# A change to a kernel

A Trainium2 kernel in raw Bass. Each change is traced through the code before it is run; then its result is given, and at the end why.

## The inputs

From the reference program:

~~~python
D_MODEL = 1024
BATCH = 1
SEQ = 512
DEPTH = 2
DEC_BATCH = 8
DEC_SEQ = 8
PAST_LEN = 256
PAGE_SIZE = 128
N_MIXERS = 2
N_A_LAYERS = (DEPTH + 1) // 2
N_B_LAYERS = DEPTH // 2
A_HEADS = 8
A_KDIM = 128
A_VDIM = 256
A_QK_WIDTH = A_HEADS * A_KDIM
A_V_WIDTH = A_HEADS * A_VDIM
A_CHUNK = 32
B_GROUPS = ((128, 1), (512, 4), (2048, 16))
B_HEADS_PER_GROUP = 4
B_HEAD_DIM = 128
B_N_HEADS = len(B_GROUPS) * B_HEADS_PER_GROUP
B_WIDTH = B_N_HEADS * B_HEAD_DIM
B_QBLOCK = 128
ROPE_THETA = 10000.0
EPS = 1e-6
kernel_name = 'hgrn2_dilated_swa_adaln_decode_step'
_drawn_inputs = setup_inputs
def setup_inputs(seed: int = 0) -> dict:
    key = jax.random.key(seed)
    ks = jax.random.split(key, 24)
    nrm = jax.random.normal
    f32 = jnp.float32
    Hg, hd = B_HEADS_PER_GROUP, B_HEAD_DIM
    return {
        'x_prompt': nrm(ks[0], (BATCH, SEQ, D_MODEL), f32),
        'x_sample': nrm(ks[1], (DEC_BATCH, DEC_SEQ, D_MODEL), f32),
        'state_hgrn': 0.5 * nrm(ks[2], (N_A_LAYERS, DEC_BATCH, A_HEADS, A_KDIM, A_VDIM), f32),
        'cache_kv_w128': nrm(ks[3], (N_B_LAYERS, DEC_BATCH, min(128, PAST_LEN), 2, Hg, hd), f32),
        'cache_kv_w512': nrm(ks[4], (N_B_LAYERS, DEC_BATCH, min(512, PAST_LEN), 2, Hg, hd), f32),
        'cache_kv_w2048': nrm(ks[5], (N_B_LAYERS, DEC_BATCH, min(2048, PAST_LEN), 2, Hg, hd), f32),
        'c_prompt': nrm(ks[6], (BATCH, D_MODEL), f32),
        'c_sample': nrm(ks[7], (DEC_BATCH, D_MODEL), f32),
        'norm_w': 1.0 + 0.01 * nrm(ks[8], (DEPTH, D_MODEL), f32),
        'ada_w': 0.5 * D_MODEL ** -0.5 * nrm(ks[9], (DEPTH, D_MODEL, 3 * D_MODEL), f32),
        'ada_b': 0.01 * nrm(ks[10], (DEPTH, 3 * D_MODEL), f32),
        'a_lower_bounds': 0.1 * nrm(ks[11], (DEPTH, A_QK_WIDTH), f32),
        'a_w_in': D_MODEL ** -0.5 * nrm(ks[12], (N_A_LAYERS, D_MODEL, 2 * A_QK_WIDTH + 2 * A_V_WIDTH), f32),
        'a_b_f': 0.1 * nrm(ks[13], (N_A_LAYERS, A_QK_WIDTH), f32),
        'a_g_norm_w': 1.0 + 0.01 * nrm(ks[14], (N_A_LAYERS, A_VDIM), f32),
        'a_w_out': A_V_WIDTH ** -0.5 * nrm(ks[15], (N_A_LAYERS, A_V_WIDTH, D_MODEL), f32),
        'b_w_in': D_MODEL ** -0.5 * nrm(ks[16], (N_B_LAYERS, D_MODEL, 4 * B_WIDTH), f32),
        'b_q_norm_w': 1.0 + 0.01 * nrm(ks[17], (N_B_LAYERS, B_HEAD_DIM), f32),
        'b_k_norm_w': 1.0 + 0.01 * nrm(ks[18], (N_B_LAYERS, B_HEAD_DIM), f32),
        'b_w_out': B_WIDTH ** -0.5 * nrm(ks[19], (N_B_LAYERS, B_WIDTH, D_MODEL), f32),
    }
def setup_inputs(seed=0):
    import zlib
    import numpy as np
    out = dict(_drawn_inputs(seed))
    spreads = {}
    factors = {'cache_kv_w128': 5.913,
     'cache_kv_w512': 8.0,
     'cache_kv_w2048': 8.0,
     'norm_w': 5.781,
     'a_g_norm_w': 8.0,
     'b_q_norm_w': 8.0,
     'b_k_norm_w': 8.0,
     'a_b_f': 3.167}
    for name, (base, spread) in spreads.items():
        noise = np.random.default_rng([zlib.crc32(name.encode()), seed]).standard_normal(out[name].shape)
        drawn = base * np.exp(spread * noise) if base else spread * noise
        out[name] = __import__('jax').numpy.asarray(drawn.astype(out[name].dtype))
    for name, factor in factors.items():
        out[name] = (out[name] * factor).astype(out[name].dtype)
    return out
~~~

## The kernel

This version passes the check below. Parts that the changes do not touch are left out, as marked.

~~~python
from contextlib import ExitStack
import numpy as np
import concourse.bass as bass
from concourse import mybir
F32 = mybir.dt.float32
F32R = mybir.dt.float32r
U8 = mybir.dt.uint8
ALU = mybir.AluOpType
ACT = mybir.ActivationFunctionType
AX_X = mybir.AxisListType.X
P = 128
D = 1024
KD = D // P
TP = 512
DB, DS = 8, 8
TS = DB * DS
T = TP + TS
HT = T // 2
HP = TP // 2
HS = HP + TS
NC_ = DB + 1
# ... lines 22 to 25 left out
CH = TP // P
LEVELS = (1, 2, 4, 8, 16, 32, 64)
MASKED = 5
BL = 32
NB = CH + 1
XS = 8
BH, BHD = 12, 128
BW = BH * BHD
GH = 4
# ... lines 35 to 40 left out
KVS = 5
TICKETS = 6
def perm(ap):
    return ap.rearrange("p (i q r) -> p r q i", q=4, r=4)
def quarters(ap):
    return ap.rearrange("p (r q i) -> p r q i", r=4, q=4)
# ... lines 47 to 95 left out
        self.eng, self.sem, self.n = eng, sem, 0
# ... lines 97 to 100 left out
def program(nc, I, O):
    with ExitStack() as ctx:
        def sb(name, shape, dt=F32, stack=ctx):
            return stack.enter_context(nc.sbuf_tensor(name, shape, dt))
        def sem(name):
            return ctx.enter_context(nc.semaphore(name))
# ... lines 107 to 113 left out
        oz_low = sb("oz_low", [P, 2 * AH, T], F32R, stack=in_place)
        in_place.close()
        oz = sb("oz", [P, 2 * AH, T])
        ident = sb("ident", [P, P])
        ones = sb("ones", [P, P])
        eps = sb("eps", [P, 1])
        ada = sb("ada", [P, 2, 3 * KD, NC_])
# ... lines 121 to 131 left out
        PJ = ctx.enter_context(nc.psum_tensor("PJ", [P, 4, 512], F32))
        X = ctx.enter_context(nc.psum_tensor("X", [P, 4, 512], F32))
# ... lines 134 to 141 left out
        raw_split = sem("raw_split")
        raw_used = sem("raw_used")
        hi_done = sem("hi_done")
        pj_ready = sem("pj_ready")
        pj_read = [sem("pj_read0"), sem("pj_read1")]
# ... lines 147 to 182 left out
        parked1, unparked1, y_t, y_read = (sem(x) for x in "parked1 unparked1 y_t y_read".split())
        y_out = [sem("y_out0"), sem("y_out1")]
# ... lines 185 to 207 left out
        split_no = {}
# ... lines 209 to 251 left out
        OUT1 = ATT0 + 12 * GH
# ... lines 253 to 271 left out
        def parts_of(key):
            i = split_no[key][0] % SPLITS
            nk, width = stream[index[key]][2:4]
            return [w[:, i, 0:nk * width].rearrange("p (k c) -> p k c", k=nk) for w in (w_hi, w_lo)]
# ... lines 276 to 299 left out
        def begin(t):
            if t >= 2:
                wait_read(nc.tensor, t - 2)
            return t % 2
# ... lines 304 to 307 left out
        def project_T(t, key, ks=range(KD), cut=HT):
            nc.tensor.wait_ge(raw_split, split_no[key][0] + 1)
            s = begin(t) if 0 in ks else t % 2
            wh, wl = parts_of(key)
# ... lines 312 to 319 left out
        def row_passes(tile, k, wh, wl):
            rows = slice(tile * P, tile * P + P)
# ... lines 322 to 427 left out
        def norm_square(eng, xT, sq, k):
            if k >= 2:
                eng.wait_ge(sq_sum, 3 + k - 1)
            slot = min(k, 1)
            pairs = ((quarters(sq[:, slot, 0:TP]), perm(xT[:, k, 0:TP])), (sq[:, slot, TP:T], xT[:, k, TP:T]))
            for out, x in pairs:
                if eng is nc.scalar:
                    ins = eng.activation(out, x, ACT.Square)
                else:
                    ins = eng.tensor_tensor(out, x, x, ALU.mult)
# ... lines 438 to 463 left out
        def amplify(m):
            dve = nc.vector
            seqs = lambda ap: ap.rearrange("p (b t) -> p b t", b=DB)
# ... lines 467 to 470 left out
        def second_norm_dve(dve, chain):
# ... lines 472 to 497 left out
            for low_seqs in (h_lo[:, :, TP:T], h_hi[:, :, T:T + TS]):
                ins = dve.tensor_tensor(low_seqs, xa[:, :, TP:T], h_hi[:, :, TP:T].bitcast(F32), ALU.subtract)
# ... lines 500 to 502 left out
        def first_norm_pe(n):
# ... lines 504 to 508 left out
            slot = (0, 2, 0, 2, 3)[n]
# ... lines 510 to 512 left out
        def first_pe(pe):
            pe.wait_ge(s_x[0], 32)
            for k in range(KD):
# ... lines 516 to 519 left out
                rows, seqs = x_turned(k)
# ... lines 521 to 554 left out
        def first_tickets(pe, k):
            pe.wait_ge(n_hx, k + 1)
            pe.wait_ge(n_lo, k + 1)
            for t in range(2):
                pe.wait_ge(raw_split, t + 1)
                wh, wl = parts_of(("w", 0, t))
# ... lines 561 to 593 left out
        def first_dve(dve, chain):
# ... lines 595 to 612 left out
            for k in range(KD):
                dve.wait_ge(x_t, k + 1)
                rows, seqs = x_turned(k)
# ... lines 616 to 714 left out
        def pool_scan(pool, h):
# ... lines 716 to 718 left out
            seqs = lambda ap: ap[:, TP:T].rearrange("p (n t) -> p n t", t=DS)
            nc.gpsimd.tensor_tensor(qz[:, b, :, 0:DS], seqs(qe[:, b]), seqs(q_[:, b]), ALU.mult).then_inc(qe_done, 1)
            nc.gpsimd.tensor_tensor(qe[:, b, 0:TP], qe[:, b, 0:TP], q_[:, b, 0:TP], ALU.mult).then_inc(qe_done, 1)
        def dve_level(dve, h, i):
# ... lines 723 to 730 left out
            else:
                if h >= 1:
                    dve.wait_ge(kt_ready, h)
                seqs = lambda ap: ap[:, TP:T].unsqueeze(1).to_broadcast([P, 2, TS])
# ... lines 735 to 737 left out
        def act_step(act, chain, h):
# ... lines 739 to 745 left out
            def z_sigmoid(h, j):
                act.wait_ge(pj_ready, ticket_w(h, 4 + j) + 1)
# ... lines 748 to 753 left out
            if new:
# ... lines 755 to 757 left out
                act.wait_ge(pj_ready, ticket_w(h, 0) + 1)
# ... lines 759 to 774 left out
            if h == AH:
# ... lines 776 to 778 left out
                for i in (6, 7):
                    for s0_, s1_, t0_, t1_ in level_blocks(i):
                        ins = act.activation(at[s0_:s1_, :, t0_:t1_], wide_at(i)[s0_:s1_], ACT.Copy)
                ins.then_inc(at_done, 1)
            if h > AH:
                oz_hi(14, 16)
            if new:
                act.wait_ge(pj_ready, ticket_w(h, 1) + 1)
                if h >= 1:
                    act.wait_ge(b_done, h)
                act.activation(halves(fg[:]), pj(1), ACT.Sigmoid, bias=bf[:, h:h + 1]).then_inc(pj_read[1], 1)
# ... lines 790 to 796 left out
                act.wait_ge(pj_ready, ticket_w(h, 2) + 1)
                act.activation(v_[:, b, 0:CH, :].rearrange("p c v -> p (c v)"),
                               PJ[:, 0:2, :].rearrange("p e n -> p (e n)"), ACT.Copy).then_inc(pj_read[0], 1)
            if scan:
                act.wait_ge(kt_ready, g + 1)
                act.activation(kr[:].rearrange("p c k -> p (c k)"), X[:, 3, :], ACT.Copy).then_inc(kr_done, 1)
                if new:
                    level_exps(4, 5)
                if h == AH:
                    act.wait_ge(up_ready, g + 1)
                    act.wait_ge(sp_out, 16 * g)
                    act.activation(sc[:, 0], X[:, 0, 0:ADV], ACT.Copy).then_inc(at_done, 1)
                act.wait_ge(orow_ready, g + 1)
                act.activation(orow[:], X[:, 2, 0:ADV], ACT.Copy).then_inc(orow_done, 1)
# ... lines 811 to 813 left out
                act.activation(os_[:], X[:, 2, 384:512].rearrange("p (j t) -> p j t", j=2), ACT.Copy).then_inc(os_done, 1)
            if new:
                level_exps(5 if scan else 6, XS)
            if new:
                act.wait_ge(pj_ready, ticket_w(h, 3) + 1)
# ... lines 819 to 821 left out
                if h < AH - 1:
                    act.wait_ge(raw_used, 4 + 4 * h)
                    act.activation(adr[:], PJ[:, 3, :], ACT.Copy).then_inc(adr_done, 1)
# ... lines 825 to 833 left out
            if h == AH:
                act.wait_ge(gram_read, 3 * g + 2)
                for q in range(4):
                    r = slice(BL * q, BL * q + BL)
                    ins = act.activation(at[r, :, r], atd[r, 0:CH], ACT.Copy)
                ins.then_inc(at_done, 1)
                oz_hi(12, 14)
            if scan:
                act.wait_ge(up_read, g + 1)
                act.dma_start(O["hgrn_prompt"][0, 0, g], sc[:, CH - 1, :]).then_inc(sp_out, 16)
                act.wait_ge(ub_read, g + 1)
                act.dma_start(O["hgrn_sample"][0, :, g].rearrange("b k v -> k b v"), s0[:, g % 2]).then_inc(s0_out[g % 2], 16)
# ... lines 846 to 852 left out
        def dve_gram(dve, chain, g, group):
# ... lines 854 to 856 left out
            if group < 2:
                for i in range(max(3 * group, 1), 3 * group + 3):
                    n = NB if i <= 3 else CH
                    ins = dve.copy_predicated(atd[:, 0:n], lev[:, i - 1, :].unsqueeze(1).to_broadcast([P, n, BL]),
# ... lines 861 to 863 left out
            else:
# ... lines 865 to 870 left out
                for x in range(2):
                    r = slice(BL * x, BL * x + BL)
                    ins = dve.tensor_copy(atz[r, x], atd[r, CH])
                for i in (6, 7) if g < AH - 1 else ():
                    for s0_, s1_, t0_, t1_ in level_blocks(i):
                        ins = dve.tensor_copy(at[s0_:s1_, :, t0_:t1_], wide_at(i)[s0_:s1_])
            ins.then_inc(gram_read, 1)
            dve.wait_ge(gram_read, 3 * g + group + 1)
        def dve_sub(dve, h, i):
# ... lines 880 to 889 left out
            else:
                for ap, o, n in ((b_[:, 0:TP], d[:, 0:TP], P), (b_[:, TP:T], d[:, TP:T], DS)):
                    bb, oo = (y.rearrange("p (c t) -> p c t", t=n) for y in (ap, o))
                    ins = dve.tensor_tensor(oo, bb[:, :, n - 1:n].to_broadcast([P, bb.shape[1], n]), bb, ALU.subtract)
                ins.then_inc(sub_done, 1)
        def dve_step(dve, chain, h):
# ... lines 896 to 903 left out
            def z_gate(h, j):
                dve.wait_ge(z_sig, 2 * h + j + 1)
                dve.tensor_tensor(halves(oz[:, 2 * h + j, :]), pj(j), halves(oz[:, 2 * h + j, :]),
                                  ALU.mult).then_inc(pj_read[j], 1)
            if new:
                dve.wait_ge(q_sig, h + 1)
                dve.tensor_tensor(halves(q_[:, b]), pj(0), halves(q_[:, b]), ALU.mult).then_inc(pj_read[0], 1)
# ... lines 911 to 928 left out
            if new:
# ... lines 930 to 934 left out
                dve.tensor_scalar(k_[:, b], fg[:], -1.0, 1.0, ALU.mult, ALU.add).then_inc(k_done, 1)
# ... lines 936 to 940 left out
            def masked_keys():
# ... lines 942 to 944 left out
                dve.tensor_tensor(kz[:], X[:, bank, c0:c0 + P].unsqueeze(1).to_broadcast(kz_in),
                                  seqm[:].unsqueeze(2).to_broadcast(kz_in), ALU.mult).then_inc(kz_done, 1)
            gram()
            if new:
                dve.wait_ge(g_done, h + 1)
                dve.tensor_tensor_scan(b_[:], reset[:], fg[:], 0.0, ALU.mult, ALU.add).then_inc(b_done, 1)
                dve.wait_ge(b_done, h + 1)
                for i in range(8):
# ... lines 953 to 959 left out
                    if i == 1:
                        dve.wait_ge(eb_done, h + 1)
                        dve.tensor_copy(dl[:, b, 0:CH], qe[:, b, P - 1:TP:P])
                        dve.tensor_copy(dl[:, b, CH:], qe[:, b, TP + DS - 1:T:DS]).then_inc(dl_done, 1)
# ... lines 964 to 970 left out
            if scan:
# ... lines 972 to 978 left out
                for c in range(1, CH):
                    ins = dve.scalar_tensor_tensor(out=sc[:, c], in0=sc[:, c - 1], scalar=dl[:, gb, c:c + 1],
# ... lines 981 to 984 left out
                ins.then_inc(up_read, 1)
# ... lines 986 to 995 left out
            def new_states(banks, done):
                dve.wait_ge(ua_ready, g + 1)
                for r in banks:
                    for m in range(2):
                        n = r % 2 * 4 + r // 2 * 2 + m
                        ins = dve.scalar_tensor_tensor(out=s0[:, gb, n], in0=s0[:, gb, n],
# ... lines 1002 to 1004 left out
                ins.then_inc(done, 1)
# ... lines 1006 to 1015 left out
        def dve_residual(dve, chain, layer, t, m, xT, yg):
            s = t % 2
            dve.wait_ge(pj_ready, t + 1)
            gate = ada[:, layer, 2 * KD + m, 0:1]
            y, ys, x = PJ[:, 2 * s:2 * s + 2, 0:HP], PJ[:, 2 * s + 1, HP:HS], xT[:, m, 0:TP]
            pairs = [(y, halves(x))]
            if layer:
                y = y.rearrange("p e (r q i) -> p e r q i", r=2, q=4)
                pairs = [(y[:, r // 2, r % 2], perm(x)[:, r]) for r in range(4)]
            for y, x in pairs:
                dve.scalar_tensor_tensor(out=x, in0=y, scalar=gate, in1=x, op0=ALU.mult, op1=ALU.add)
            seqs = lambda ap: ap.rearrange("p (b t) -> p b t", b=DB)
            chain(dve.tensor_tensor(seqs(yg[:, s]), seqs(ys),
                                    ada[:, layer, 2 * KD + m, 1:].unsqueeze(2).to_broadcast([P, DB, DS]), ALU.mult))
            dve.tensor_tensor(xT[:, m, TP:T], xT[:, m, TP:T], yg[:, s], ALU.add).then_inc(pj_read[s], 1)
# ... lines 1031 to 1068 left out
        def pe_turn_seq_keys(pe, g):
# ... lines 1070 to 1074 left out
            pe.transpose(X[:, bank, c0:c0 + P], kh[:, TP:T + TS], ident[:]).then_inc(kt_ready, 1)
# ... lines 1076 to 1111 left out
        def pe_new_states(pe, g):
            for m in range(2):
                for r in range(4):
                    rows = slice(32 * r, 32 * r + 32)
# ... lines 1116 to 1221 left out
        def pe_out(pe, name, m, blocks):
            layer, nk = (0, 8) if name == "out0" else (1, 6)
            t = (OUT0, OUT1)[layer] + m
            for n in blocks:
                if n % nk == 0:
                    pe.wait_ge(raw_split, split_no[(name, m, n // nk)][0] + 1)
                if n == 0:
                    begin(t)
                if m == 0:
                    pe.wait_ge(ol_done, 2 * AH * layer + n + 1)
                wh, wl = parts_of((name, m, n // nk))
                blk = n if layer == 0 else n % 3 * GH + n // 3
                lo = oz_low[:, blk, :]
                for i, (a, b) in enumerate(((wh, o_hi(n)), (wh, lo), (wl, o_hi(n)))):
                    for e, (x, z) in enumerate(((0, HP), (HP, T))):
                        last = pe.matmul(PJ[:, 2 * (t % 2) + e, 0:z - x], a[:, n % nk, :], b[:, x:z],
# ... lines 1238 to 1240 left out
            if blocks and blocks[-1] == 2 * nk - 1:
                last.then_inc(pj_ready, 1)
        def o_hi(n):
            return h_flat[n // 8][:, n % 8 * T:(n % 8 + 1) * T]
        def oz_hi(n0, n1):
            act = nc.scalar
            act.wait_ge(pj_ready, OUT0)
            for n in range(n0, n1):
                act.wait_ge(fin_done, n + 1)
                act.activation(o_hi(n), oz[:, n, :], ACT.Copy).then_inc(oh_done, 1)
        def oz_lo(n0, n1):
            for n in range(n0, n1):
                nc.vector.wait_ge(oh_done, n + 1)
                nc.vector.tensor_tensor(oz_low[:, n, :], oz[:, n, :], o_hi(n).bitcast(F32),
# ... lines 1255 to 1264 left out
        tail = oz[:].rearrange("p a b -> p (a b)")[:, BH * T:]
        tail_at = [0]
        def in_tail(*shape):
# ... lines 1268 to 1270 left out
            assert tail_at[0] <= (2 * AH - BH) * T
# ... lines 1272 to 1279 left out
        rows = sb("rows", [P, 2, CH + 1, 2, BHD], stack=st2)
# ... lines 1281 to 1287 left out
        kvc = sb("kvc", [P, KVS, DB, BHD], stack=st2)
        kcT = sb("kcT", [P, DB, P], stack=st2)
        pz = sb("pz", [P, 4, DB, 32], stack=st2)
# ... lines 1291 to 1295 left out
        qs = in_tail(DB, 32)
# ... lines 1297 to 1325 left out
        masks_raw = p0_all
        n0, n12 = 2 * P, 2 * P
        masks = ((m0, masks_raw[:, 0:n0], I["c_mask0"]),
                 (m12[:].rearrange("p g k -> p (g k)"), masks_raw[:, n0:n0 + n12], I["c_mask12"]),
                 (ms_, masks_raw[:, n0 + n12:n0 + n12 + MS], I["c_masks"]))
        xpark1 = nc.dram_tensor("xpark1", (P, KD * T), F32, kind="Internal").ap()
        st3 = ExitStack()
# ... lines 1333 to 1338 stand in the diff
        TILE_AT = (0, TP - 320, TP - 192, TP)
        SEG = (0, 192, 512, MS)
        GROUP_OF = (0, 1, 1, 2)
        kv_total, kv_count = [], [0] * KVS
        def kv_tile(j, i):
            return (8 * j + i) % KVS
        def kv_load(sp, j, i):
# ... lines 1346 to 1352 left out
            slot = m % KVS
            src = I[CACHES[n]][0, :, :, side, j, :].rearrange("b k c -> k b c")
            if n == 3:
                parts = [(kvc[16 * x:16 * x + 16, slot], src[x:PAST:16]) for x in range(DS)]
            else:
                k0 = P * (n == 2)
                parts = [(kvc[:, slot], src[k0:k0 + P])]
            for dst, ap in parts:
                sp.dma_start(dst, ap).then_inc(kv_in[slot], 16)
        def kv_value(j, i):
            m = 8 * j + i
            return 16 * sum(DS if x % 4 == 3 else 1 for x in range(m % KVS, m + 1, KVS))
        def store_rows(sp, side, g, j, tiles, done):
            name = ("kv128", "kv512", "kv2048")[g]
            out = O[name + "_prompt"][0, 0, :, side, j, :]
# ... lines 1368 to 1371 left out
            out = O[name + "_sample"][0, :, :, side, j, :].rearrange("b t c -> (b t) c")
            sp.dma_start(out, tiles[0:TS, CH, :]).then_inc(done, 16)
        def store_k(sp, j, g):
            w = 3 * j + g
            sp.wait_ge(rows_done, 3 * w + 3)
            store_rows(sp, 0, g, j, rows[:, w % 2, :, 1, :], k_out[w % 2])
        def store_v(sp, j):
            sp.wait_ge(v0_done, j + 1)
            sp.wait_ge(pj_read[1], (ticket_a(j, 7)) // 2 + 1)
            sp.dma_start(O["kv128_prompt"][0, 0, :, 1, j, :], vr[:, 0, CH - 1, :]).then_inc(v_out, 16)
            sp.dma_start(O["kv128_sample"][0, :, :, 1, j, :].rearrange("b t c -> (b t) c"), vr[0:TS, 0, CH, :]).then_inc(v_out, 16)
            for g in (1, 2):
                store_rows(sp, 1, g, j, vr[:, g], v_out)
        after = {}
        def at_piece(key, ahead, what, *args):
            after.setdefault(index[key] + ahead, []).append((what, args))
        for j in range(GH):
# ... lines 1389 to 1394 left out
            for i in range(5, 8):
                at_piece(("a", j, 11), min(i - 2, 5) if j < GH - 1 else 3, kv_load, j, i)
            if j < GH - 1:
# ... lines 1398 to 1401 left out
        def chunk_in(j, g, c):
# ... lines 1403 to 1405 left out
            elif j == 0 and g == 0:
                out = PJ[:, 2 * c:2 * c + 2, 0:256]
            else:
                out = PJ[:, bank, :].rearrange("p (t f) -> p t f", t=2)
            return out.rearrange("p t (s c) -> p t s c", s=2)
        def seq_rows(j, g):
            return X[:, 2, 0:256] if j == 0 and g == 0 else PJ[:, 2, 0:256]
        def rope_act(act, chain, j, g, c):
# ... lines 1414 to 1417 left out
            else:
                act.wait_ge(pj_ready, ticket_a(j, 2 * g + c // 2) + 1)
# ... lines 1420 to 1428 left out
            for x in range(2 * n):
                ins = act.activation(sq_[0:p, x * BHD:(x + 1) * BHD],
                                     chunk_in(j, g, c)[:, x // 2, x % 2, :], ACT.Square,
                                     accum_out=ssum[0:p, u % 2, x:x + 1])
            chain(ins)
# ... lines 1434 to 1436 left out
        def rope_dve(dve, chain, j, g, c):
# ... lines 1438 to 1445 left out
            done = (a_xn, pj_read[0], seq_xn)[c]
            dve.tensor_tensor(xn, chunk_in(j, g, c), rr[0:p, u % 2, 0:2 * n].rearrange("p (t s) -> p t s", t=n)
                              .unsqueeze(3).to_broadcast([p, n, 2, BHD]), ALU.mult).then_inc(done, 1)
# ... lines 1449 to 1452 left out
            dst = rows[0:p, w % 2, t0:t0 + n]
            dve.tensor_tensor(dst, xn, tcos[0:p, t0:t0 + n], ALU.mult).then_inc(a_cos, 1)
            dve.wait_ge(a_cos, u + 1)
        def wait_xn(eng, j, g, c):
            if c == 1:
                wait_read(eng, ticket_a(j, 2 * g))
            else:
                eng.wait_ge(a_xn if c == 0 else seq_xn, 3 * j + g + 1)
        def rope_pool(pool, j, g, c):
# ... lines 1462 to 1475 left out
            nc.gpsimd.tensor_tensor(out, out, ra[0:p, 0:n * 256], ALU.add).then_inc(rows_done, 1)
        def rows_k(pe, j, t, tile, kk, first):
            key = ("a", j, t + kk)
            pe.wait_ge(raw_split, split_no[key][0] + 1)
# ... lines 1480 to 1495 left out
        def pe_first_rows(pe):
# ... lines 1497 to 1508 left out
            for k in range(KD):
                if k == 3:
                    turn_late_ada(pe)
                if k % 4 == 0:
                    pe.wait_ge(raw_split, split_no[("a", 0, k // 4)][0] + 1)
# ... lines 1514 to 1525 left out
            last.then_inc(pj_ready, 1)
# ... lines 1527 to 1532 left out
            last.then_inc(pj_ready, 1)
        def pe_rows_23s(pe, j, t):
# ... lines 1535 to 1541 left out
            for tile in (3, 4):
                rows_k(pe, j, t, tile, 1, False).then_inc(pj_ready, 1)
        def pe_v0_rows(pe, j):
# ... lines 1545 to 1548 left out
            pe.transpose(X[:, 1, 0:P], vt0[:, TP:TP + P], ident[:]).then_inc(v0_t, 1)
# ... lines 1550 to 1783 left out
        def act_attention(act, chain, j):
            a, old = j - 1, j > 0
            def qkt(g):
# ... lines 1787 to 1795 left out
                act.activation(qkT[:, g, :, TP:T], X[:, 2, 0:2 * P].rearrange("p (s t) -> p s t", s=2)[:, :, 0:TS],
                               ACT.Copy).then_inc(qkt_read, 1)
            def rows_out(a):
                act.wait_ge(vc_used, a + 1)
                act.activation(prow.rearrange("p g c -> p (g c)"), X[:, 2, 0:3 * P], ACT.Copy).then_inc(prow_done, 1)
            def pt_out(a, i):
# ... lines 1802 to 1805 left out
                act.activation(pt_flat[:, x0:x0 + (2 * TP if i else 7 * P)],
                               X[:, 0:2, :].rearrange("p e n -> p (e n)")[:, 0:(2 * TP if i else 7 * P)],
                               ACT.Copy).then_inc(pt_read, 1)
            def kt(n):
# ... lines 1810 to 1812 left out
                act.activation(kcT[:].rearrange("p (e b) k -> p e (b k)", e=2), X[:, 0:2, :], ACT.Copy).then_inc(kc_read, 1)
            def exps(g):
                act.wait_ge(s_max, 3 * j + g + 1)
                for r in range(CH):
# ... lines 1817 to 1820 left out
                    ins = act.activation(x, x, ACT.Exp, scale=SCALE, bias=low, accum_out=total)
                ins.then_inc(s_exp, 1)
# ... lines 1823 to 1827 left out
            def z_sigmoid(k):
                act.wait_ge(pj_ready, ticket_a(j, k) + 1)
                act.activation(halves(oz[:, (k - 9) * GH + j, :]), pj(k), ACT.Sigmoid).then_inc(za_sig, 1)
            def vt0_out():
                act.wait_ge(pj_ready, ticket_a(j, 8) + 1)
# ... lines 1833 to 1837 left out
                act.activation(vt0[:, TP:T], PJ[:, 1, HP:HS], ACT.Copy).then_inc(pj_read[0], 1)
            def v0_out():
                act.wait_ge(v0_t, j + 1)
                act.activation(vr[:, 0, 0:CH, :], X[:, 0, :].rearrange("p (t c) -> p t c", c=P), ACT.Copy)
                act.activation(vr[0:TS, 0, CH, :], X[0:TS, 1, 0:P], ACT.Copy).then_inc(v0_done, 1)
# ... lines 1843 to 1848 left out
            def pts_out(a):
# ... lines 1850 to 1852 left out
                act.activation(pts[0:TS], X[0:TS, 2, 4 * TS:7 * TS].rearrange("p (n t) -> p n t", n=3),
                               ACT.Copy).then_inc(pts_read, 1)
            def o1_hi(n0, n1):
                for n in range(n0, n1):
                    act.wait_ge(pj_ready, OUT1)
                    act.wait_ge(o_read, n + 1)
                    act.wait_ge(os1_read, n // 3 + 1)
                    act.activation(o_hi(n), oz[:, n % 3 * GH + n // 3, :], ACT.Copy).then_inc(oh_done, 1)
            for k in range(12 if j < GH - 1 else 8):
# ... lines 1862 to 1865 left out
                elif 7 <= k <= 8:
                    if k == 7:
# ... lines 1868 to 1871 left out
                        act.wait_ge(pj_ready, ticket_a(j, 6) + 1)
                        for g in range(2):
                            ins = act.activation(vr[:, 1 + g, 0:CH, :], PJ[:, 0:2, :].rearrange(
                                "p e (t g c) -> p g (e t) c", g=2, c=P)[:, g], ACT.Copy)
                        ins.then_inc(pj_read[0], 1)
                        act.wait_ge(pj_ready, ticket_a(j, 7) + 1)
# ... lines 1878 to 1947 left out
        def dve_attention(dve, chain, j):
            a, old = j - 1, j > 0
            def mask(g):
# ... lines 1951 to 1954 left out
                if g == 0:
                    for t0, t1, c0 in ((0, 1, P), (1, CH, 0)):
                        ins = dve.scalar_tensor_tensor(
# ... lines 1958 to 1960 left out
                else:
                    x = p12[:, g - 1]
                    parts = ((nm[:, g], x),)
                    ins = dve.scalar_tensor_tensor(
                        out=x, in0=m12[:, g - 1, :].unsqueeze(1).to_broadcast([P, CH, P]), scalar=NEG,
                        in1=X[:, 1 + g, :].rearrange("p (r k) -> p r k", k=P), op0=ALU.mult, op1=ALU.add)
                ins.then_inc(s_mask, 1)
                dve.wait_ge(s_mask, 3 * j + g + 1)
                for low, x in parts:
                    ins = dve.tensor_reduce(out=low, in_=x, axis=AX_X, op=ALU.max, negate=True)
# ... lines 1971 to 1973 left out
            def mask_s(jj, g):
# ... lines 1975 to 1980 left out
                dve.scalar_tensor_tensor(out=x, in0=ms_[:, c0:c1], scalar=NEG, in1=s_rows(g),
                                         op0=ALU.mult, op1=ALU.add).then_inc(ss_mask, 1)
# ... lines 1983 to 1985 left out
            def weigh(n, nmx, w, low, n_max, maxes, done):
# ... lines 1987 to 1989 left out
                dve.tensor_tensor(w, low.unsqueeze(1).to_broadcast([n, 3, low.shape[1]]), nmx, ALU.subtract).then_inc(done, 1)
# ... lines 1991 to 2002 left out
            def z_gate(k):
                dve.wait_ge(za_sig, 3 * j + k - 8)
                z = halves(oz[:, (k - 9) * GH + j, :])
                dve.tensor_tensor(z, pj(k), z, ALU.mult).then_inc(pj_read[k % 2], 1)
                wait_read(dve, ticket_a(j, k))
            def scale_p():
# ... lines 2009 to 2011 left out
                dve.tensor_tensor(swap_z[:, 0:4 * CH].rearrange("p (t r) -> p t r", t=CH), of_t.unsqueeze(2).to_broadcast([P, CH, 4]),
                                  cx[:, 0].unsqueeze(1).to_broadcast([P, CH, 4]), ALU.mult).then_inc(swap_in, 1)
                dve.tensor_tensor(p12[:], p12[:], cx[:, 1:3].unsqueeze(3).to_broadcast([P, 2, CH, P]),
                                  ALU.mult).then_inc(p_scaled, 1)
            def stats_in():
# ... lines 2017 to 2020 left out
                dve.tensor_tensor(swap_z[:].rearrange("p (r x) -> p r x", r=4),
                                  nat.rearrange("p s t -> p (s t)").unsqueeze(1).to_broadcast(shape),
                                  of_r.unsqueeze(2).to_broadcast(shape), ALU.mult).then_inc(swap_in, 1)
            def stats_out():
# ... lines 2025 to 2027 left out
                dve.tensor_tensor(picked, X[:, 2, 384:384 + 8 * CH].rearrange("p (x t) -> p x t", t=CH),
                                  of_t.unsqueeze(1).to_broadcast(shape), ALU.mult).then_inc(swap_read, 1)
# ... lines 2030 to 2032 left out
            def scale_p0(a):
# ... lines 2034 to 2036 left out
                dve.tensor_tensor(picked, X[:, 0, 384:384 + 4 * CH].rearrange("p (t r) -> p t r", t=CH),
                                  of_r.unsqueeze(1).to_broadcast(shape), ALU.mult).then_inc(swap_read, 1)
                dve.wait_ge(swap_read, 2 * a + 2)
                chain(dve.tensor_reduce(out=cx0, in_=picked, axis=AX_X, op=ALU.add))
                for t0, t1, c0 in ((0, 1, P), (1, CH, 0)):
                    x = p0[:, t0:t1, c0:]
                    ins = dve.tensor_tensor(x, x, cx0[:, t0:t1].unsqueeze(2).to_broadcast([P, t1 - t0, 2 * P - c0]), ALU.mult)
                ins.then_inc(p_scaled, 1)
# ... lines 2045 to 2047 left out
            def seq_scale(a):
# ... lines 2049 to 2051 left out
                for g in range(3):
                    x = ps_[:, SEG[g]:SEG[g + 1]]
                    ins = dve.tensor_scalar(x, x, cxs[:, g:g + 1], None, ALU.mult)
                ins.then_inc(ps_scaled, 1)
            def gate_seqs(a):
                dve.wait_ge(os_turned, a + 1)
                z = oz[:, a:BH:GH, TP:T]
                dve.tensor_tensor(z, z, X[:, 2, 0:3 * TS].rearrange("p (g t) -> p g t", g=3),
                                  ALU.mult).then_inc(os1_read, 1)
            def o1_lo(n0, n1):
                for n in range(n0, n1):
                    dve.wait_ge(oh_done, 2 * AH + n + 1)
                    blk = n % 3 * GH + n // 3
                    dve.tensor_tensor(oz_low[:, blk, :], oz[:, blk, :], o_hi(n).bitcast(F32),
                                      ALU.subtract).then_inc(ol_done, 1)
            for k in range(12 if j < GH - 1 else 8):
# ... lines 2068 to 2077 left out
                elif k == 7:
                    add_halves(AH + 4 * j + 3, PJ[:, 2, 0:256], seq_sum, vr[0:TS, 1:3, CH, :])
# ... lines 2080 to 2116 left out
            if j == GH - 1:
# ... lines 2118 to 2124 left out
                split_lo(("out1", 0, 0))
# ... lines 2126 to 2129 left out
                split_lo(("out1", 0, 1))
# ... lines 2131 to 2136 left out
                split_lo(("out1", 1, 0))
# ... lines 2138 to 2144 left out
                o1_lo(6, BH)
        def attention_tables(dve, chain):
# ... lines 2147 to 2149 left out
            for s in range(2):
                for x in range(2):
                    w, w2 = (qkw[:, s, y * h:(y + 1) * h].unsqueeze(1).to_broadcast([P, CH + 1, h]) for y in (x, 1 - x))
# ... lines 2153 to 2165 left out
        def pe_y(pe, m):
            wait_read(pe, OUT1 + m)
            if m >= 2:
                pe.wait_ge(y_read, m - 1)
            bank = 2 * (m % 2)
            for t in range(CH):
                pe.transpose(X[:, bank, t * P:(t + 1) * P], xT2[:, m, t * P:(t + 1) * P], ident[:])
            pe.transpose(X[:, bank + 1, 0:P], xT2[:, m, T - P:T], ident[:]).then_inc(y_t, 1)
        def act_y(act, m):
            act.wait_ge(y_t, m + 1)
            bank = 2 * (m % 2)
            if m >= 2:
                act.wait_ge(y_out[m % 2], 32 * (m // 2))
            act.activation(yr[:, m % 2, 0:CH, :], X[:, bank, :].rearrange("p (t f) -> p t f", t=CH), ACT.Copy)
            act.activation(yr[TS:P, m % 2, CH, :], X[TS:P, bank + 1, 0:P], ACT.Copy).then_inc(y_read, 1)
        def store_y(act, m):
            act.wait_ge(y_read, m + 1)
            f = slice(m * P, (m + 1) * P)
            act.dma_start(O["y_prompt"][0, :, f].rearrange("(t p) f -> p t f", p=P),
# ... lines 2185 to 2190 stand in the diff
            x_tiles = I["x_prompt"][0].rearrange("(t p) f -> p t f", p=P)
            sp.dma_start(ident[:], I["c_ident"]).then_inc(s_ident, 16)
            sp.dma_start(x_row[:, 0:CH, 0:D // 2], x_tiles[:, :, 0:D // 2]).then_inc(s_x[0], 16)
            sp.dma_start(x_row[0:TS, CH, :], I["x_sample"].rearrange("b t f -> (b t) f")).then_inc(s_x[0], 16)
            sp.dma_start(x_row[:, 0:CH, D // 2:D], x_tiles[:, :, D // 2:D]).then_inc(s_x[1], 16)
            def first_ada_in(c):
                for q in range(4):
                    sp.dma_start(pre[:, 4 * c + q, :].rearrange("p (k c) -> p k c", k=2),
                                 cols(adaw[0], 2 * q, 2, c * 512, 512)).then_inc(pre_in[c], 16)
            first_ada_in(0)
            for n, (key, src, nk, width, freed) in enumerate(stream):
# ... lines 2202 to 2244 left out
                    wait_read(sp, OUT0 + 7)
                    sp.dma_start(xpark1, xT1[:].rearrange("p k t -> p (k t)")).then_inc(parked1, 16)
                for what, args in after.get(n, ()):
                    what(sp, *args)
                if key == ("out1", 1, 1):
                    sp.wait_ge(os1_read, GH)
                    sp.wait_ge(k_out[0], 80 * 6)
# ... lines 2252 to 2259 stand in the diff
            nc.gpsimd.memset(eps[:], EPS).then_inc(ones_done, 1)
            nc.gpsimd.memset(scT[:], 0.0).then_inc(ones_done, 1)
            for n in range(3):
                s = n % 2 * 2
                pool.wait_ge(n_sq, 2 * n + 2)
                nc.gpsimd.tensor_tensor(nsq[:, s], nsq[:, s], nsq[:, s + 1], ALU.add).then_inc(sq_sum, 1)
            pool.wait_ge(n_ms, 5)
# ... lines 2267 to 2269 left out
            nc.gpsimd.tensor_tensor(twice[:], ident[:, 0:TS], ident[:, TS:P], ALU.add).then_inc(ones_done, 1)
            for h in range(AH + 1):
                if h < AH:
                    pool_scan(pool, h)
                if 1 <= h <= AH - 2:
                    pool.wait_ge(sq_done, h)
                    nc.gpsimd.tensor_tensor(sq0[:, 0], sq0[:, 0], sq0[:, 1], ALU.add).then_inc(sum_done, 1)
# ... lines 2277 to 2284 left out
            for j in range(GH):
# ... lines 2286 to 2288 left out
                for g in range(3):
# ... lines 2290 to 2292 left out
                    nc.gpsimd.tensor_copy(qs[:, :, 0:DS], qkT[:, g, 0, TP:T].rearrange("p (b t) -> p b t", b=DB)).then_inc(qs_done, 1)
        @block.scalar
        def _(act):
# ... lines 2296 to 2316 left out
                split_hi(("a", 0, kk))
            second_norm_act(act, chain)
            act.wait_ge(parked1, 16)
            for j in range(GH):
                act_attention(act, chain, j)
            for m in range(KD):
                split_out(split_hi, "out1", m)
# ... lines 2324 to 2331 stand in the diff
            dve.wait_ge(c_sig, 1)
            dve.tensor_tensor(c_sg[:], c_sg[:], c_row[:], ALU.mult).then_inc(c_silu, 1)
            dve.wait_ge(c_t, 1)
            dve.wait_ge(ones_done, 3)
            dve.tensor_copy(scT[:, :, 0:NC_], X[:, 3, 0:KD * NC_].rearrange("p (k n) -> p k n", k=KD)).then_inc(c_sb, 1)
            first_dve(dve, chain)
            split_lo(("w", 0, 2))
# ... lines 2339 to 2348 left out
            for m in range(KD):
# ... lines 2350 to 2360 left out
                dve_residual(dve, chain, 0, OUT0 + m, m, xT1, yg)
# ... lines 2362 to 2367 left out
                    add_square(nsq1, m)
            second_norm_dve(dve, chain)
            dve.wait_ge(tab_done, 1)
            dve.wait_ge(parked1, 16)
            dve.memset(rows[TS:P, :, CH], 0.0)
            for j in range(GH):
                dve_attention(dve, chain, j)
# ... lines 2375 to 2381 stand in the diff
            for _ in range(WARM):
                pe.matmul(X[:, 0, 0:P], ones[:], ones[:], start=True, stop=True)
            pe.wait_ge(c_silu, 1)
            pe.wait_ge(s_ident, 16)
            for k in range(KD):
                last = pe.transpose(X[:, 3, k * NC_:(k + 1) * NC_], c_sg[:, k * P:(k + 1) * P], ident[0:NC_, 0:NC_])
            last.then_inc(c_t, 1)
# ... lines 2389 to 2393 left out
            out0_units(16)
            for m in range(1, KD):
                pe_out(pe, "out0", m, range(8 if m == 1 else 0, 16))
            norm_pe(nsq1, 0)
            late_ada(range(0, 2))
            norm_pe(nsq1, 1)
            late_ada(range(2, 4))
# ... lines 2401 to 2411 stand in the diff
OUTPUTS = (("y_prompt", (1, TP, D)), ("y_sample", (DB, DS, D)),
           ("hgrn_prompt", (1, 1, AH, ADK, ADV)), ("hgrn_sample", (1, DB, AH, ADK, ADV)),
           ("kv128_prompt", (1, 1, 128, 2, GH, BHD)), ("kv128_sample", (1, DB, DS, 2, GH, BHD)),
           ("kv512_prompt", (1, 1, TP, 2, GH, BHD)), ("kv512_sample", (1, DB, DS, 2, GH, BHD)),
           ("kv2048_prompt", (1, 1, TP, 2, GH, BHD)), ("kv2048_sample", (1, DB, DS, 2, GH, BHD)))
def kernel(**inputs):
    import concourse.bacc as bacc
    from concourse.bass_utils import run_bass_kernel_spmd
    nc = bacc.Bacc("TRN2", target_bir_lowering=False, num_devices=1)
    arrays, I, O = {}, {}, {}
    given = {name: np.ascontiguousarray(inputs[name]) for name in INPUTS}
    given.update(constants())
    for name, a in given.items():
        arrays[f"in_{name}_dram"] = a
        I[name] = nc.dram_tensor(f"in_{name}_dram", a.shape, mybir.dt.from_np(a.dtype), kind="ExternalInput").ap()
    for name, shape in OUTPUTS:
        O[name] = nc.dram_tensor(f"out_{name}_dram", shape, F32, kind="ExternalOutput").ap()
    program(nc, I, O)
    got = run_bass_kernel_spmd(nc, [arrays], core_ids=[0]).results[0]
    return tuple(got[f"out_{name}_dram"] for name, _ in OUTPUTS)
~~~

## The check

Each version is built for the chip and then run in the instruction-level simulator with its race detector on. The run must end, and the outputs must be finite and agree with the reference within bounds. A version can fail by a data race, a semaphore race, a deadlock, NaN or inf, wrong values, a read of memory that it has not written, or a refusal by the build. The simulator fills memory that was never written with NaN and refuses most reads of bytes that still belong to an earlier tile.

## Change 1, to the kernel above

~~~diff
--- before.py
+++ after.py
@@ -1333,6 +1333,7 @@
         xT2 = sb("xT2", [P, KD, T], stack=st3)
         yg2 = sb("yg2", [P, 2, TS], stack=st3)
         yr = sb("yr", [P, 2, CH + 1, P], stack=st3)
+        xe = sb("xe", [P, TP], stack=st3)
         st3.close()
         SCALE = BHD ** -0.5
         CACHES = ("cache_kv_w128", "cache_kv_w512", "cache_kv_w512", "cache_kv_w2048")
@@ -2185,6 +2186,62 @@
                          yr[:, m % 2, 0:CH, :]).then_inc(y_out[m % 2], 16)
             act.dma_start(O["y_sample"][:, :, f].rearrange("b t f -> (b t) f"),
                          yr[TS:P, m % 2, CH, :]).then_inc(y_out[m % 2], 16)
+        LAST = KD - 1
+        def pe_last_column(pe):
+            t = OUT1 + LAST
+            begin(t)
+            for e, x, z in ((1, HP, T), (0, 0, HP)):
+                for n in range(BH):
+                    if n % 6 == 0 and e:
+                        pe.wait_ge(raw_split, split_no[("out1", LAST, n // 6)][0] + 1)
+                    wh, wl = parts_of(("out1", LAST, n // 6))
+                    lo = oz_low[:, n % 3 * GH + n // 3, :]
+                    for i, (a, b) in enumerate(((wh, o_hi(n)), (wh, lo), (wl, o_hi(n)))):
+                        last = pe.matmul(PJ[:, 2 * (t % 2) + e, 0:z - x], a[:, n % 6, :], b[:, x:z],
+                                         start=(n == 0 and i == 0), stop=(n == BH - 1 and i == 2))
+                last.then_inc(pj_ready, 1)
+                if e:
+                    pe_y(pe, LAST - 1)
+            for part, banks in ((0, 0), (1, 1)):
+                pe.wait_ge(pj_read[1], (OUT1 + LAST) // 2 + part + 1)
+                if part == 0:
+                    pe.wait_ge(y_read, LAST)
+                for n in range(2):
+                    r = END_R[part] + n
+                    last = pe.transpose(X[:, part, n * P:(n + 1) * P], xe[:, r * P:(r + 1) * P], ident[:])
+                if part == 0:
+                    last = pe.transpose(X[0:TS, part, 2 * P:3 * P], xT2[:, LAST, TP:T], ident[:])
+                last.then_inc(y_t, 1)
+        END_R = (2, 0)
+        def dve_last_column(dve, chain):
+            t, gate = OUT1 + LAST, ada[:, 1, 2 * KD + LAST, 0:1]
+            s = t % 2
+            chain(dve.tensor_copy(quarters(xe[:]), perm(xT2[:, LAST, 0:TP])))
+            for part, e in enumerate((1, 0)):
+                dve.wait_ge(pj_ready, t + part + 1)
+                r = END_R[part]
+                x = xe[:, r * P:(r + 2) * P]
+                ins = dve.scalar_tensor_tensor(out=x, in0=PJ[:, 2 * s + e, 0:HP], scalar=gate, in1=x,
+                                               op0=ALU.mult, op1=ALU.add)
+                if part == 0:
+                    seqs = lambda ap: ap.rearrange("p (b t) -> p b t", b=DB)
+                    chain(dve.tensor_tensor(seqs(yg2[:, s]), seqs(PJ[:, 2 * s + 1, HP:HS]),
+                                            ada[:, 1, 2 * KD + LAST, 1:].unsqueeze(2).to_broadcast([P, DB, DS]), ALU.mult))
+                    ins = dve.tensor_tensor(xT2[:, LAST, TP:T], xT2[:, LAST, TP:T], yg2[:, s], ALU.add)
+                ins.then_inc(pj_read[s], 1)
+        def act_last_column(act):
+            slot = LAST % 2
+            act.wait_ge(y_out[slot], 32 * (LAST // 2))
+            for part, r in enumerate(END_R):
+                act.wait_ge(y_t, LAST + part + 1)
+                ins = act.activation(yr[:, slot, r:r + 2, :], X[:, part, 0:2 * P].rearrange("p (r f) -> p r f", r=2), ACT.Copy)
+                if part == 0:
+                    ins = act.activation(yr[0:TS, slot, CH, :], X[0:TS, part, 2 * P:3 * P], ACT.Copy)
+                ins.then_inc(y_read, 1)
+        def store_last(eng, part, q):
+            f, r, slot = slice(LAST * P, KD * P), END_R[part], LAST % 2
+            rows = O["y_prompt"][0, :, f].rearrange("(i q r) f -> q i r f", q=4, r=4)
+            eng.dma_start(rows[q][:, r:r + 2], yr[32 * q:32 * q + 32, slot, r:r + 2, :]).then_inc(y_out[slot], 16)
         block = ctx.enter_context(nc.Block())
         @block.sync
         def _(sp):
@@ -2252,8 +2309,16 @@
                     sp.wait_ge(k_out[1], 80 * 6)
                     sp.wait_ge(v_out, 192 * GH)
                     sp.dma_start(xT2[:].rearrange("p k t -> p (k t)"), xpark1).then_inc(unparked1, 16)
-            for x in range(2):
-                sp.wait_ge(y_out[x], 32 * (KD // 2))
+            sp.wait_ge(y_read, LAST + 1)
+            sp.dma_start(O["y_sample"][:, :, LAST * P:].rearrange("b t f -> (b t) f"),
+                         yr[0:TS, LAST % 2, CH, :]).then_inc(y_out[LAST % 2], 16)
+            for q in range(4):
+                store_last(sp, 0, q)
+            sp.wait_ge(y_read, LAST + 2)
+            store_last(sp, 1, 2)
+            store_last(sp, 1, 3)
+            sp.wait_ge(y_out[0], 32 * (KD // 2))
+            sp.wait_ge(y_out[1], 32 * (KD // 2 - 1) + 16 * 9)
         @block.gpsimd
         def _(pool):
             nc.gpsimd.memset(ones[:], 1.0).then_inc(ones_done, 1)
@@ -2324,8 +2389,10 @@
                 if m:
                     act_y(act, m - 1)
                     store_y(act, m - 1)
-            act_y(act, KD - 1)
-            store_y(act, KD - 1)
+            act_last_column(act)
+            for q in range(2):
+                act.wait_ge(y_read, LAST + 2)
+                store_last(act, 1, q)
         @block.vector
         def _(dve):
             chain = Count(dve, dve_ch)
@@ -2375,7 +2442,9 @@
             dve.wait_ge(unparked1, 16)
             for m in range(KD):
                 split_out(split_lo, "out1", m)
-                dve_residual(dve, chain, 1, OUT1 + m, m, xT2, yg2)
+                if m < LAST:
+                    dve_residual(dve, chain, 1, OUT1 + m, m, xT2, yg2)
+            dve_last_column(dve, chain)
         @block.tensor
         def _(pe):
             pe.wait_ge(ones_done, 1)
@@ -2401,11 +2470,11 @@
             for j in range(GH):
                 pe_attention(pe, j)
             pe_last(pe)
-            for m in range(KD):
+            for m in range(LAST):
                 pe_out(pe, "out1", m, range(BH))
                 if m:
                     pe_y(pe, m - 1)
-            pe_y(pe, KD - 1)
+            pe_last_column(pe)
 INPUTS = ("x_prompt", "x_sample", "state_hgrn", "cache_kv_w128", "cache_kv_w512", "cache_kv_w2048", "c_prompt",
           "c_sample", "norm_w", "ada_w", "ada_b", "a_lower_bounds", "a_w_in", "a_b_f", "a_g_norm_w", "a_w_out",
           "b_w_in", "b_q_norm_w", "b_k_norm_w", "b_w_out")
~~~

### Trace

1. The diff, in order.
 - `xe`, [P, 512] F32 (2048 bytes per partition), is added after `yr` in `st3`.
 - Four engine functions and `store_last` are added. They touch PJ banks 2 and 3, X banks 0 and 1, `pj_ready`, `pj_read[1]`, `y_t`, `y_read`, `y_out[1]`, `xe`, `xT2`, `yg2` and `yr`.
 - SP issues seven stores of the last column and waits for new totals.
 - ACT ends with `act_last_column` and two stores.
 - DVE skips `dve_residual` for m=7 and calls `dve_last_column`.
 - PE loops over m=0..6, then calls `pe_last_column`.

2. Parity and tickets. `store_v` waits on `pj_read[1]` for `ticket_a(j, 7)` and `vt0_out` increments `pj_read[0]` for ticket 8, so attention tickets start even. `OUT1 = ATT0 + 12 * GH` is then even, and t = OUT1+7 is odd. So s=1 and the PJ banks are 2 and 3. The existing form of the read wait is t//2+1. The PE waits are (OUT1+7)//2+1 and +2, and DVE now increments `pj_read[1]` twice for this ticket. `pj_ready` reaches t+1 after e=1 and t+2 after e=0, which are the two DVE waits.

3. Matmul coverage. For e=1, columns 256:576 (320 wide) go to bank 3. For e=0, columns 0:256 go to bank 2. Each bank gets 12*3=36 matmuls, started at n=0, i=0 and stopped at n=11, i=2. The Trainium skill's PSUM page limits a clear to the `has_written` bits of the bank written, not its data, so starting bank 2 cannot change the finished sums in bank 3. The block index `n % 3 * GH + n // 3` equals `blk` in `pe_out`.

4. Are both split weights still present during the second pass? The e=1 pass waits for both halves of key m=7, and that pass comes first. No out1 key follows m=7, so no later split takes either slot. The omitted `ol_done` wait applies only to m==0 in `pe_out`, and PE has passed it.

5. Does DVE reading PJ collide with PE? DVE reads bank 3 after t+1 while PE writes bank 2, and reads bank 2 after t+2 when PE writes only X. `begin(t)` still waits for ticket OUT1+5, the previous user of both banks.

6. Token order. `perm` gives token 16i+4q+r, and `quarters(xe[:])` places it at r*128+q*32+i. `dve_residual` reads bank e as r=2e, 2e+1. Part 0 uses e=1 and `END_R[0]=2`, hence `xe[:, 256:512]`; part 1 uses e=0 and r=0. All four r values are covered once. `scalar_tensor_tensor` takes one PSUM tensor and `xe` from SBUF, which is legal.

7. Same-engine dependencies on DVE. The copy into `xe` goes through `chain`, as in `dve_residual`, where `chain` stands between the `yg` write and its read. The `yg2` product is chained before the add. The part 0 increment sits on the add, behind the `xe` write in the same in-order engine. PE waits for it before reading both. Part 1 writes `xe[:, 0:256]`, disjoint from the part 0 reads.

8. X banks. `pe_y(6)` uses bank 2*(6%2)=0, thus X banks 0 and 1, and raises `y_t` to 7. Part 0 waits `y_read >= 7`, meaning `act_y(6)` has read both banks. Part 0 writes only bank 0, including `X[0:64, 0, 256:384]`, and sets `y_t` to 8. Part 1 writes bank 1 and sets 9. ACT may read bank 0 meanwhile, but that is another bank. The [128, 64] input with the 128-square identity gives [64, 128], matching the operand.

9. ACT values. The slot is 1. `y_out[1]` at 32*3=96 covers m=1, 3 and 5. Waits on `y_t` are 8 and 9; `y_read` becomes 8 and 9. Part 0 writes `yr` rows 2, 3 and CH on partitions 0:64; part 1 writes rows 0 and 1, disjoint from SP's part 0 DMA reads.

10. Stores. `rows[q][:, r:r+2]` is [32, 2, 128], matching `yr[32q:32q+32, 1, r:r+2]`, and partition 32q+i with row r is token 16i+4q+r. SP issues the sample, four part 0 and q=2, 3 of part 1; ACT issues q=0, 1. That makes nine stores, and the final wait is 96+144=240. Can these mixed increments meet ACT's wait at 96? No: every one follows `y_read >= 8`, which ACT raises after that wait. The last wait takes the full total, so two issuing queues are harmless. `y_out[0]` gets 4*32=128, as waited.

11. Cycle check. ACT does the m=7 split, then `act_y(6)`, then the last column. PE's e=1 pass needs the splits; `pe_y(6)` needs DVE's ticket OUT1+6 and `y_read >= 5`. DVE finishes both m=6 and its m=7 split first. PE's part 0 wait needs DVE part 0 and `act_y(6)`, both already enabled. No engine waits in a circle.

12. What lies under `xe`? `st3` holds 18432+512+5120 = 24064 bytes, and 26112 with `xe`. The line closing `st2` is not printed, but the reload of `xT2` waits for `k_out`, `v_out` and `os1_read`, which points to reuse of its space. `rows`, `kvc`, `kcT` and `pz` alone hold 38912 bytes, so the peak should not grow. Could an older user still be active there? DVE writes `xe` after waiting for ticket OUT1+6, which follows all attention work on PE, and after ACT's m=7 split, which follows ACT's attention. Pool's results and the cache loads were consumed by those engines, and row stores were awaited before the reload. The exact old tenant is in left-out lines.

13. Weighing. Counts, token layout, banks and totals agree. The riskiest new access is the DVE write of `xe` over retired attention storage, closed by `dve.wait_ge(pj_ready, t + 1)` in the m=6 residual; next is PE's reuse of X bank 0, closed by `pe.wait_ge(y_read, LAST)`. The remaining doubt is the unseen placement of `xe`. The forecast is that this version passes.

Verdict before the run: it passes the check (chance of passing: 86 in 100).

### Result

The version passed the check.

## Why change 1 passed

A near version failed with a data race:

~~~text
PsumBankConflict: PSUM bank conflict (core 0): PE WRITE(X) and the earlier Activation READ(X) both use PSUM bank 4, partitions 0-31, and nothing orders them: the earlier instruction is Activation instruction #853 and engine PE is only synchronized with Activation instructions through #852.
Prior Instruction I-2916 : ACT Activation wait:S[y_out0]>=96 out=[dt.float32@yr_set:[[1280, 128], [1, 512]]] in=[dt.float32@X_set:[[2048, 128], [1, 512]], 0, 1, 0] func=ActivationFunctionType.Copy 
[cut]
~~~

From that version to this one:

~~~diff
--- before.py
+++ after.py
@@ -2206,5 +2206,5 @@
                 pe.wait_ge(pj_read[1], (OUT1 + LAST) // 2 + part + 1)
                 if part == 0:
-                    pe.wait_ge(y_read, LAST - 1)
+                    pe.wait_ge(y_read, LAST)
                 for n in range(2):
                     r = END_R[part] + n
~~~

The easiest place to break is PE's reuse of X bank 0. `pe_y(pe, LAST - 1)` puts column 6 into X banks 0 and 1, and `act_y` for m=6 copies them out. `pe_last_column` then transposes into `X[:, part, ...]`, starting with bank 0.

`act_y` raises `y_read` once per column, on its second copy. A value of 6 therefore covers m=0 to 5, and 7 is the first value that proves the column 6 copies are finished. The line `pe.wait_ge(y_read, LAST)` waits for 7. Part 1, which writes X bank 1, needs no `y_read` wait of its own, since both copies of column 6 precede that increment.

The near version waited for `LAST - 1`, which is 6. Its message names PE WRITE(X) against an Activation READ(X) in PSUM bank 4 that waits for `y_out0` >= 96 and reads 512 elements. That is the first copy of `act_y` at m=6, because 32 * (6 // 2) = 96. PE was synchronized only through #852, and the read is #853.

The deciding rule comes from the message and the PSUM page of the Trainium skill: two engines' accesses to one bank and quadrant must be ordered. The counts come from the code.

The trace in hindsight. Step 8 decided it: it counted `y_t` to 7, required `y_read >= 7` and tied that to `act_y(6)` having read both banks. The near run confirms that this wait carries the order. Step 1 miscounts the additions: the diff adds three engine functions (`pe_last_column`, `dve_last_column`, `act_last_column`) and `store_last`, not four and `store_last`; nothing later rests on that count. Step 13 ranked the placement of `xe` above this reuse. The placement in step 12 rested on left-out lines, as did the absence of a later split in step 4. The pass settles both doubts for the simulator only; a run on the chip was not run.

To carry over. When a specialised last iteration reuses a PSUM bank that another engine drains, count that engine's semaphore by hand and check that the wait covers the drain of the immediately preceding use, not the one before it.
